# A change to a kernel

A Trainium2 kernel in raw Bass. Each change is traced through the code before it is run; then its result is given, and at the end why.

## The inputs

From the reference program:

~~~python
D_MODEL = 1024
BATCH = 1
SEQ = 256
DEPTH = 2
CTX_LEN = 256
GRID_W = 64
FOURIER_WIDTH = D_MODEL // 4
FOURIER_GROUPS = 4
FOURIER_GROUP_DIM = FOURIER_WIDTH // FOURIER_GROUPS
POOL_WINDOWS = (2, 4, 8, 16)
POOL_WIDTH = D_MODEL // 4
POOL_GROUP_DIM = POOL_WIDTH // len(POOL_WINDOWS)
HEAD_DIM = 64
Q_WIDTH = D_MODEL // 2
N_HEADS = Q_WIDTH // HEAD_DIM
N_KV_HEADS = N_HEADS // 4
GQA_GROUP = N_HEADS // N_KV_HEADS
KV_WIDTH = N_KV_HEADS * HEAD_DIM
ROPE_THETA = 10000.0
ROPE_AX_FREQS = HEAD_DIM // 4
Q_BLOCK = 128
N_BRANCHES = 3
OFF_P = FOURIER_WIDTH
OFF_Q = OFF_P + POOL_WIDTH
OFF_K = OFF_Q + Q_WIDTH
OFF_V = OFF_K + KV_WIDTH
OFF_G = OFF_V + KV_WIDTH
IN_COLS = OFF_G + N_BRANCHES * D_MODEL
PEER_HEADS = 8
PEER_KEYS = 128
PEER_EXPERTS = PEER_KEYS * PEER_KEYS
PEER_TOPK = 16
PEER_KEY_DIM = 128
PEER_QDIM = 2 * PEER_KEY_DIM
PEER_CHUNK = 128
EPS = 1e-6
MIX_WIDTH = 2 * D_MODEL
BLOCK = 128
SWA_HEADS = (MIX_WIDTH // 4) // HEAD_DIM
SWA_WINDOW = 128
def setup_inputs(seed=0):
    out = dict(first_inputs(seed))
    for name, value in second_inputs(seed + 1).items():
        if name != "x":
            out[name + "_2"] = value
    return out
def setup_inputs(seed=0):
    import zlib
    import numpy as np
    out = dict(_drawn_inputs(seed))
    spreads = {}
    factors = {'ctx': 2.732,
     'norm_mix': 4.743,
     'pool_scale': 6.209,
     'q_norm': 8.0,
     'k_norm': 8.0,
     'norm_ffn': 3.415,
     'swa_sinks_2': 8.0,
     'ssm_norm_w_2': 3.658,
     'norm_xq_w_2': 8.0,
     'norm_mem_w_2': 8.0}
    for name, (base, spread) in spreads.items():
        noise = np.random.default_rng([zlib.crc32(name.encode()), seed]).standard_normal(out[name].shape)
        drawn = base * np.exp(spread * noise) if base else spread * noise
        out[name] = jnp.asarray(drawn.astype(out[name].dtype))
    for name, factor in factors.items():
        out[name] = (out[name] * factor).astype(out[name].dtype)
    return out
~~~

## The kernel

This version passes the check below. Parts that the changes do not touch are left out, as marked.

~~~python
from contextlib import ExitStack
import numpy as np
import concourse.bass as bass
from concourse import mybir
from concourse.alu_op_type import AluOpType as ALU
ACT = mybir.ActivationFunctionType
F32 = mybir.dt.float32
U32 = mybir.dt.uint32
I32 = mybir.dt.int32
AX = mybir.AxisListType.X
P = 128
DM = 1024
KD = DM // P
# ... lines 14 to 19 left out
SLOT = 4096
TOPK = 16
PEER_HEADS = 8
PICKS = PEER_HEADS * TOPK
EXPERTS = 128 * 128
ROWS = 8
# ... lines 26 to 35 left out
        self.sem = nc.alloc_semaphore(name)
        self.total = 0
        self.base = 0
    def one(self, by=1):
        self.total += by
        return self.sem, by
    def at(self, n):
        return self.sem, self.base + n
# ... lines 44 to 69 left out
    row = (tok // 64).astype(np.float32)[:, None] * inv
# ... lines 71 to 81 left out
def build_kernel(nc, io, out):
    ctx = ExitStack()
    def area(name, cols, dt=F32):
        return nc.alloc_sbuf_tensor(name, [P, cols], dt)[:, :]
    ring = area("ring", 2 * SLOT)
    stream = area("stream", 4 * DM).rearrange("p (t d) -> p t d", t=4)
    turned = area("turned", KD * 512)
    turned_s = [turned[:, 2048 * s:2048 * s + 2048].rearrange("p (k t) -> p k t", k=KD) for s in range(2)]
    proj = area("proj", 9216)
    mixed = area("mixed", 4 * DM)
    mixed_v = mixed.rearrange("p (t d) -> p t d", t=4)
    lifted = area("lifted", 4096)
    gate_rows = area("gate_rows", 4 * DM)
    heads = area("heads", 4096)
# ... lines 96 to 108 left out
    psum = nc.alloc_psum_tensor("psum", [P, 8, 512], F32)
    ident, ones, iota16 = common[:, 0:128], common[:, 128:256], common[:, 256:272]
    def signal(name):
        return Signal(nc, name)
    products = signal("products")
    read_v, read_a = signal("read_v"), signal("read_a")
    step_v, step_a = signal("step_v"), signal("step_a")
    ready_v, ready_a, ready_g = signal("ready_v"), signal("ready_a"), signal("ready_g")
    packs_loaded = signal("packs_loaded")
    loaded = signal("loaded")
    stored = signal("stored")
# ... lines 120 to 125 stand in the diff
    every = [products, read_v, read_a, step_v, step_a, ready_v, ready_a, ready_g, loaded, stored]
    def open_stage():
        for s in every:
            s.base = s.total
    def chain(eng, step, ins):
        ins.then_inc(*step.one())
        eng.wait_ge(*step.now())
# ... lines 133 to 145 left out
        for b, (c0, c1) in enumerate(((0, 512), (512, 1024), (1024, 1280))):
            plan_block(("w_in", l, b), io["w_in"][l], c0, c1)
    def plan_merge(l, part):
        for cb, br, gates, branches in merge_jobs(part):
            c0 = 512 * cb
# ... lines 151 to 227 left out
    def slot_view(n):
        key, cols, parts = plan[n]
        k = parts[0][2].shape[1]
        place = lent if slot_of[n] == 2 else ring[:, slot_of[n] * SLOT:(slot_of[n] + 1) * SLOT]
        return place[:, 0:k * cols].rearrange("p (k n) -> p k n", k=k)
    def issue_loads(sp):
        while issued[0] < len(plan):
# ... lines 235 to 238 left out
            if slot_of[n] == 2 and gathers_ahead(n):
                if gathers_done[0] < gathers_ahead(n):
                    return
                sp.wait_ge(rows_used.sem, ROWS + gathers_ahead(n) * 4 * PICKS)
            if before is not None:
                sp.wait_ge(*used[before])
            for p0, np_, src in plan[n][2]:
                sp.dma_start(slot_view(n)[p0:p0 + np_, :, :], src).then_inc(landed[slot_of[n]].sem, 16)
# ... lines 247 to 251 left out
        return slot_view(n)
    def release(signal_=None):
# ... lines 254 to 259 stand in the diff
                host[0].advance(dve, us)
    def run_stage(tensor=None, vector=None, scalar=None, sync=None):
        if host[0]:
            return run_guest(host[0].block, tensor, vector, scalar, sync)
# ... lines 264 to 277 left out
    def run_guest(block, tensor, vector, scalar, sync):
        start = meeting.total
        def meet(eng):
            eng.drain()
            eng.sem_inc(*meeting.one())
            eng.wait_ge(meeting.sem, start + 3)
# ... lines 284 to 303 left out
    def setup_stage():
# ... lines 305 to 363 left out
        with nc.Block() as block:
# ... lines 365 to 369 left out
            def _(pe):
                pe.wait_ge(*packs_loaded.now())
                for a, rows in enumerate(heights):
                    pe.transpose(psum[:, a, 0:rows], row_packs[0:rows, a, :], ident[0:rows, 0:rows]).then_inc(*products.one())
            @block.vector
            def _(dve):
                dve.memset(soft, 0.0).then_inc(rows_used.sem, ROWS)
# ... lines 377 to 379 left out
                c0 = where["c"][0]
# ... lines 381 to 387 left out
            def _(act):
                act.wait_ge(*step_v.at(6))
                c0 = where["c"][0]
                act.activation(silu_c[:, 0:16], columns[:, c0:c0 + 16], ACT.Tanh, scale=0.5).then_inc(*step_a.one())
# ... lines 392 to 395 left out
    def gate_row(which, s):
        return gate_rows[:, (2 * which + s) * DM:(2 * which + s + 1) * DM]
    def ada_stage(l, sync=None):
        open_stage()
        mods_v = mods.rearrange("p (j s) -> p j s", s=2)
        cond = silu_c[:, 16:32].rearrange("p (k s) -> p k s", s=2)
        gain1, gain2 = (norm_cols[:, 16 * i:16 * i + 16].rearrange("p (k s) -> p k s", s=2) for i in range(2))
        diag = [soft[:, 128 * i:128 * i + 128] for i in range(4)]
# ... lines 404 to 414 stand in the diff
                w = take(pe, ("ada", l, b))
                if b >= 2:
                    pe.wait_ge(*ready_a.at(b - 1))
                for k in range(KD):
                    mm = pe.matmul(psum[0:2, b % 2, :], cond[:, k, :], w[:, k, :], start=k == 0, stop=k == KD - 1)
                mm.then_inc(*products.one())
                release()
                if b >= 1:
                    turn(pe, b - 1)
# ... lines 424 to 439 stand in the diff
                chain(dve, step_v, dve.scalar_tensor_tensor(
                    out=gain, in0=mods_v[:, 8 * m:8 * m + 8, :], scalar=1.0,
                    in1=g.unsqueeze(2).broadcast_to([P, 8, 2]), op0=ALU.add, op1=ALU.mult))
            for i, (w, s, k) in enumerate(gate_list):
                if i >= 4:
                    dve.wait_ge(*products.at(24 + i - 3))
                dve.tensor_scalar(diag[i % 4], ident, mods_v[:, 8 * (2 + 3 * w) + k, s:s + 1], None, ALU.mult).then_inc(*ready_v.one())
        def scalar(act):
            for b in range(12):
# ... lines 449 to 451 left out
                act.copy(rows, psum[0:2, b % 2, :]).then_inc(*ready_a.one())
# ... lines 453 to 459 stand in the diff
    def first_shift(which, k, s):
        j = (0 if which == 0 else 3) * 8 + k
# ... lines 462 to 473 left out
    def norm_stage(tiles, gain, shift, place=None, sync=None):
        open_stage()
        n = len(tiles)
        def scalar(act):
            for i, t in enumerate(tiles):
                act.activation(mixed_v[:, t, :], stream[:, t, :], ACT.Square,
                               accum_out=stats[:, t:t + 1]).then_inc(*ready_a.one())
            for g in range(1, 2 * n, 2):
# ... lines 482 to 486 left out
                ins.then_inc(*read_a.one())
        def vector(dve):
            for i0 in range(0, n, 2):
                t = tiles[i0]
                yield 5.0
                dve.wait_ge(*ready_a.at(i0 + 2))
# ... lines 493 to 496 left out
            for g in range(0, 2 * n, 2):
                yield 5.0
                dve.wait_ge(*products.at(g + 1))
                for q in range(4):
                    k, t = 4 * (g % 2) + q, tiles[g // 2]
                    ins = dve.tensor_scalar(turned_s[t // 2 if place is None else place][:, k, (t % 2) * P:(t % 2) * P + P], psum[:, g % 8, q * P:q * P + P],
                                            gain(k, t), shift(k, t) if shift else 0.0, ALU.mult, ALU.add)
                ins.then_inc(*read_v.one())
        def tensor(pe):
            for g in range(2 * n):
                t = tiles[g // 2]
                pe.wait_ge(*ready_v.at(g // 2 + 1))
                for q in range(4):
                    k = 4 * (g % 2) + q
                    mm = pe.transpose(psum[:, g % 8, q * P:q * P + P], mixed_v[:, t, k * P:k * P + P], ident)
                mm.then_inc(*products.one())
# ... lines 513 to 531 stand in the diff
                        ins = dve.tensor_scalar(dst, src, scale, None, ALU.mult) if scale != 1.0 else dve.tensor_copy(dst, src)
                    else:
                        ins = dve.tensor_scalar(dst, src, scale, None, ALU.mult)
                ins.then_inc(*read_v.one())
        def scalar(act):
# ... lines 537 to 543 stand in the diff
                ins.then_inc(*read_a.one())
# ... lines 545 to 550 stand in the diff
            for it in items:
                adding = isinstance(dst, tuple)
                groups.append((job, it, "v" if adding or (len(groups) % 2 == 0 and not beside) else "a"))
        order = {"v": 0, "a": 0}
        nth = []
# ... lines 556 to 558 left out
        def tensor(pe):
            g = 0
            for job in jobs:
                keys, kind, items, lhs, dst = job
# ... lines 563 to 567 left out
                k_total = sum(w.shape[1] for w in weights)
                k0 = 0
                for j, w in enumerate(weights):
# ... lines 571 to 586 stand in the diff
                    if j < len(weights) - 1:
                        mm.then_inc(*half_used.one())
# ... lines 589 to 593 left out
            if beside:
                pe.wait_ge(*read_a.at(nth[g - 7]))
                beside[2](pe, (g % 8, (g + 1) % 8))
        def vector(dve):
# ... lines 598 to 600 left out
            for g, (job, it, e) in enumerate(groups):
# ... lines 602 to 605 left out
                dst = job[4]
                if isinstance(dst, tuple):
# ... lines 608 to 617 stand in the diff
                else:
                    d = dst(it)
# ... lines 620 to 626 stand in the diff
                if e != "a":
# ... lines 628 to 630 left out
                d = job[4](it)
# ... lines 632 to 638 stand in the diff
    def normed(k, t):
        return turned_s[t // 2][:, k, (t % 2) * P:(t % 2) * P + P]
# ... lines 641 to 653 left out
    def branch_stage(l, s):
# ... lines 655 to 658 left out
        def tensor(pe):
            for u, ch in enumerate(units):
# ... lines 661 to 664 left out
                mm.then_inc(*products.one())
# ... lines 666 to 671 left out
                mm.then_inc(*products.one())
            for u, ch in enumerate(units):
                pe.wait_ge(*read_v.at(u + 1))
                pe.matmul(psum[:, 2 * u, 0:256], c_ch, turned_f[:, u, 0:256], start=True, stop=False)
                pe.matmul(psum[:, 2 * u, 0:256], s_ch, turned_f[:, u, 256:512], start=False, stop=True).then_inc(*products.one())
                pe.wait_ge(*read_a.at(u + 1))
                pe.matmul(psum[:, 2 * u + 1, 0:256], pool_blocks[:, (2 * l + ch) * P:(2 * l + ch + 1) * P], pooled[:, u, :],
                          start=True, stop=True).then_inc(*products.one())
        def vector(dve):
            for u in range(len(units)):
                yield 4.0
                dve.wait_ge(*products.at(2 * u + 1))
                dve.tensor_copy(turned_f[:, u, :], psum[:, 2 * u, :]).then_inc(*read_v.one())
            for u, ch in enumerate(units):
                dve.wait_ge(*products.at(2 * len(units) + 2 * u + 1))
                dve.tensor_copy(four_t[s][:, ch, :], psum[:, 2 * u, 0:256]).then_inc(*read_v.one())
        def scalar(act):
            for u in range(len(units)):
                act.wait_ge(*products.at(2 * u + 2))
                act.copy(pooled[:, u, :], psum[:, 2 * u + 1, 0:256]).then_inc(*read_a.one())
# ... lines 692 to 701 left out
    def rotate_work(l, tiles, base, cos, sin, axes, gains):
# ... lines 703 to 709 left out
        def vector(dve):
            for t in tiles:
# ... lines 712 to 736 left out
                if t < 2:
# ... lines 738 to 750 left out
                    chain(dve, step_v, dve.tensor_tensor(out=dst[:, 512:640], in0=a[:, 512:640], in1=b[:, 512:640],
                                                         op=ALU.add))
        return vector
    def attention_stage(units, temps, wide):
        open_stage()
        n = len(units)
        s_buf, p_buf, t_buf = ([temps[:, w * i:w * i + w] for i in range(i0, i0 + m)]
                               for i0, m, w in ((0, 2, wide), (2, 3, wide), (5, 2, wide)))
        def nth_product(i, what):
            count = 0
            for r in range(n + 3):
                for w, lag in ((0, 0), (1, 2), (2, 3)):
                    if 0 <= r - lag < n:
# ... lines 764 to 769 stand in the diff
            return 2 * i + 3 if i < n - 1 else 2 * n
        def tensor(pe):
            for i in range(n + 3):
                if i < n:
                    u = units[i]
                    if i >= 3:
                        pe.wait_ge(*ready_a.at(i - 2))
                    for j, (a, b) in enumerate(u["scores"]):
                        mm = pe.matmul(psum[:, i % 3, 0:u["keys"]], a, b, start=j == 0, stop=j == len(u["scores"]) - 1)
                    mm.then_inc(*products.one())
                if 0 <= i - 2 < n:
                    j = i - 2
                    pe.wait_ge(*ready_v.at(divided(j)))
                    if j >= 2:
                        pe.wait_ge(*read_a.at(j - 1))
                    for k in range(units[j]["keys"] // P):
                        mm = pe.transpose(psum[:, 3 + j % 2, k * P:k * P + P], p_buf[j % 3][:, k * P:k * P + P], ident)
                    mm.then_inc(*products.one())
                if i >= 3:
                    j = i - 3
                    pe.wait_ge(*read_a.at(j + 1))
                    if j >= 2:
# ... lines 792 to 798 stand in the diff
                            mm = pe.matmul(o, a, b, start=k == 0, stop=k == kt - 1)
                    mm.then_inc(*products.one())
        def vector(dve):
            for i in range(n + 4):
                if i < n:
                    u = units[i]
                    keys = u["keys"]
                    yield 7.0
                    dve.wait_ge(*products.at(nth_product(i, 0)))
                    src = psum[:, i % 3, 0:keys]
                    if u.get("mask") is not None:
                        dst = s_buf[i % 2][:, 0:keys]
                        if i >= 2:
                            dve.wait_ge(*ready_a.at(i - 1))
                        if u.get("shift") is not None:
                            chain(dve, step_v, dve.scalar_tensor_tensor(out=dst, in0=src, scalar=u["shift"], in1=u["mask"],
                                                                        op0=ALU.add, op1=ALU.add))
                        else:
                            chain(dve, step_v, dve.tensor_tensor(out=dst, in0=src, in1=u["mask"], op=ALU.add))
# ... lines 818 to 824 left out
                if 1 <= i <= n:
                    j = i - 1
                    keys = units[j]["keys"]
                    total, extra, inv = (soft[:, 4 * (j % 3) + q:4 * (j % 3) + q + 1] for q in (1, 2, 3))
                    dve.wait_ge(*ready_a.at(j + 1))
# ... lines 830 to 832 left out
                    dve.tensor_scalar(p_buf[j % 3][:, 0:keys], p_buf[j % 3][:, 0:keys], inv, None,
                                      ALU.mult).then_inc(*ready_v.one())
                if i >= 4:
# ... lines 836 to 843 stand in the diff
                if i < n:
                    u = units[i]
                    keys = u["keys"]
                    act.wait_ge(*ready_v.at(maxima(i)))
                    if i >= 3:
                        act.wait_ge(*products.at(nth_product(i - 3, 1)))
                    neg, total, extra = (soft[:, 4 * (i % 3) + q:4 * (i % 3) + q + 1] for q in range(3))
                    if u.get("sink") is not None:
                        act.activation(extra, u["sink"], ACT.Exp, bias=neg).then_inc(*step_a.one())
                    src = psum[:, i % 3, 0:keys] if u.get("mask") is None else s_buf[i % 2][:, 0:keys]
                    act.activation(p_buf[i % 3][:, 0:keys], src, ACT.Exp, bias=neg, accum_out=total).then_inc(*ready_a.one())
                if i >= 2:
                    j = i - 2
                    keys = units[j]["keys"]
                    act.wait_ge(*products.at(nth_product(j, 1)))
                    if j >= 2:
                        act.wait_ge(*products.at(nth_product(j - 2, 2)))
                    act.copy(t_buf[j % 2][:, 0:keys], psum[:, 3 + j % 2, 0:keys]).then_inc(*read_a.one())
# ... lines 862 to 867 stand in the diff
        sources = (four_t[s], pool_t[s], attn_t[s])
        tanh = [sims_area[:, 512 * i:512 * i + 512] for i in range(2)]
        tmp = sims_area[:, 1024:1536]
# ... lines 871 to 879 left out
        def tensor(pe):
            q = 0
            for cb, br, gates, branches in jobs:
                src = sources[br]
# ... lines 884 to 893 stand in the diff
                if branches:
# ... lines 895 to 901 stand in the diff
                q += 2
        def scalar(act):
            for q, ((_, _, gates, _), _) in enumerate(units):
                if not gates:
                    continue
# ... lines 907 to 913 stand in the diff
                yield 9.5
                next(others, None)
                kept = attention_gate[:, t % 2, 512 * cb:512 * cb + 512]
                if gates:
                    dve.wait_ge(*read_a.at(q + 1))
                if not branches:
                    dve.tensor_scalar(kept, tanh[q % 2], 1.0, None, ALU.add).then_inc(*read_v.one())
                    continue
# ... lines 922 to 928 stand in the diff
                    ins = dve.tensor_tensor(out=dst, in0=kept, in1=branch, op=ALU.mult)
                ins.then_inc(*read_v.one())
                dve.wait_ge(*read_v.now())
# ... lines 932 to 944 left out
    sims = sims_area.rearrange("p (t h n) -> p t h n", t=2, h=16)
    picks_u = area("picks_u", 4 * PICKS, U32).rearrange("p (t j) -> p t j", t=4)
    probs_g = area("probs_g", 4 * PICKS).rearrange("p (t j) -> p t j", t=4)
    def keys_stage(l, s):
        open_stage()
        nt = 2
        n_tok = P * nt
        keys_t = lifted[:, 2048 * s:2048 * s + 2048]
        qt = [proj[:, n_tok * i:n_tok * (i + 1)] for i in range(4)]
        def tensor(pe):
            w = take(pe, ("keys", l))
            for g in range(4):
                for q in range(4):
                    mm = pe.transpose(psum[:, g, q * P:q * P + P], w[:, 4 * g + q, :], ident)
                mm.then_inc(*products.one())
            release()
# ... lines 961 to 969 stand in the diff
                    release()
                if h >= 1:
                    dot(pe, h - 1)
# ... lines 973 to 982 stand in the diff
            for g in range(4):
                dve.wait_ge(*products.at(g + 1))
                dve.tensor_copy(keys_t[:, 512 * g:512 * g + 512], psum[:, g, :]).then_inc(*read_v.one())
            search, searched = search_work(dve, 2 * s), 0
            for h in range(16):
                yield 6.0
# ... lines 989 to 995 stand in the diff
                        next(search)
                        searched += 1
            for need in search_needs[searched:]:
                yield 7.0
                dve.wait_ge(*read_a.at(need + 1))
# ... lines 1001 to 1003 left out
            return 2 * h + 3 if h < 15 else 32
# ... lines 1005 to 1011 stand in the diff
    best = heads_hi[:, 0:256].rearrange("p (h k) -> p h k", h=16)
# ... lines 1013 to 1018 left out
    def sixteen(dve, searches):
        last = [None] * len(searches)
        for part in range(5):
            for i, (values, indices, src) in enumerate(searches):
# ... lines 1023 to 1025 left out
                if part in (0, 3):
                    ins = dve.max(values[:, span], src)
                elif part in (1, 4):
                    ins = dve.max_index(indices[:, span], values[:, span], src)
                else:
                    ins = dve.match_replace(src, values[:, span], src, -3e38)
                ins.then_inc(*step_v.one())
# ... lines 1033 to 1048 left out
    def topk_stage(l, t):
# ... lines 1050 to 1058 left out
        def vector(dve):
# ... lines 1060 to 1064 left out
            for side in range(2):
# ... lines 1066 to 1075 left out
                keys = best_i.rearrange("p (h s) k -> p h s k", s=2)[:, :, side, :]
# ... lines 1077 to 1090 left out
            dve.wait_ge(*ready_a.at(1))
# ... lines 1092 to 1096 left out
        def scalar(act):
            act.wait_ge(*ready_v.at(1))
            act.activation(probs_g[:, t, :], top, ACT.Exp).then_inc(*ready_a.one())
# ... lines 1100 to 1105 stand in the diff
            self.block, self.s = block, s
            self.phases = [(t, which) for t in (2 * s, 2 * s + 1) for which in range(2)]
            self.base = rows_used.total
# ... lines 1109 to 1117 left out
        def finish(self, dve):
            while self.row < len(self.phases) * PICKS:
                at = self.row % (2 * PICKS)
                left = min(stop - at for stop in (EARLY, PICKS, PICKS + LATE, 2 * PICKS) if stop > at)
                self.rows(dve, 1 if self.row % ROWS or PICKS <= at < PICKS + ROWS else left)
# ... lines 1123 to 1128 stand in the diff
            if which == 1 and j == LATE:
                self.weigh(dve, t, EARLY, PICKS)
            if n == 1:
                self.one_row(dve, t, which, self.row % ROWS, j, self.base + self.row, None)
            else:
                with dve.Fori(0, n // ROWS) as i:
                    for u in range(ROWS):
                        self.one_row(dve, t, which, u, j + u, self.base + self.row + u, i)
            self.row += n
# ... lines 1138 to 1143 stand in the diff
            if i is None:
                dve.wait_ge(gathered[u].sem, 16 * ((row - ROWS) // ROWS + 1))
                weight = dots[:, j:j + 1]
            else:
                dve.wait_ge(gathered[u].sem, step * 16 + 16 * ((row - ROWS) // ROWS + 1))
# ... lines 1149 to 1163 stand in the diff
            c = -2.0 * float(np.sqrt(2.0 / np.pi))
            shift = 1.5 * 2.0 ** 23
# ... lines 1166 to 1180 left out
            chain(dve, step_v, dve.tensor_scalar(cube, arg, 1.0, None, ALU.add))
            chain(dve, step_v, dve.reciprocal(arg, cube))
# ... lines 1183 to 1192 stand in the diff
        def gpsimd(pool):
            for ph in range(4):
                t, which = 2 * s + ph // 2, ph % 2
                if which == 0:
                    pool.wait_ge(picked.sem, picked0 + t % 2 + 1)
                for j in range(PICKS):
                    u = j % ROWS
                    pool.wait_ge(rows_used.sem, base + ph * PICKS + j - ROWS + 1)
                    pool.indirect_dma_start(
                        out=row_slots[u], out_offset=None, in_=tables_dram[which],
                        in_offset=bass.IndirectOffsetOnAxis(ap=picks_u[:, t, j:j + 1], axis=0),
                    ).then_inc(gathered[u].sem, 16)
        with nc.Block() as block:
            work = RowWork(block, s, [gelu_row[:, PICKS * i:PICKS * i + PICKS] for i in range(6)], row_us)
            block.gpsimd(gpsimd)
            if sync:
                block.sync(sync)
            host[0] = work
            for guest in guests:
                guest()
            host[0] = None
            @block.vector
            def _(dve):
                work.finish(dve)
            @block.sync
            def _(sp):
                issue_loads(sp)
                if stored.total:
                    sp.wait_ge(*stored.now())
        rows_used.total += PICKS * 4
        gathers_done[0] += 1
    def turn_heads(s, tiles):
        q_t, k_t = heads[:, 2048:3072].rearrange("p (c t) -> p c t", c=4), heads[:, 3072:3584]
        groups = []
# ... lines 1227 to 1262 left out
    def input_norm(l, tiles, place=None):
# ... lines 1264 to 1266 left out
        def lhs(k, t):
            return normed(k, t) if place is None else turned_s[place][:, k, (t % 2) * P:(t % 2) * P + P]
# ... lines 1269 to 1284 left out
    def mix_early(l):
        return [lambda: input_norm(l, [0, 1], 1), lambda: project(l, 0, False, 1), lambda: branch_stage(l, 0),
                lambda: rotate_stage(l, [0, 1], attention_base(0), cos1, sin1, 2, True),
                lambda: turn_heads(0, [0, 1]), lambda: merge_stage(l, 0, "early", 1)]
# ... lines 1289 to 1300 left out
    def first_block():
        ada_stage(0, lambda sp: sp.wait_ge(*loaded.now()))
        input_norm(0, [0, 1, 2, 3])
# ... lines 1304 to 1311 stand in the diff
                      + [lambda l=l: memory_stages(l) for l in range(DEPTH)], 1.2, load_second)
    upper = tables[:, 0:512].rearrange("p (k t) -> p k t", k=2)
# ... lines 1314 to 1334 left out
    def load_second(sp):
        sp.dma_start(tables[:, 0:2304], io["second"]).then_inc(*loaded.one(16))
        for t in range(2):
            sp.dma_start(stream[:, 2 + t, :], io["mem_2"][0, t * P:t * P + P, :]).then_inc(*loaded.one(16))
# ... lines 1339 to 1357 left out
        e, r, s, acc = (soft[:, 224 + 48 * i:272 + 48 * i].rearrange("p (t h) -> p t h", t=2) for i in range(4))
        a_row = soft[:, 416:432]
        cw, cb = where["conv_w_2"][0] + 48 * l, where["conv_b_2"][0] + 12 * l
        tanh = [heads[:, 256 * i:256 * i + 256] for i in range(4)]
# ... lines 1362 to 1444 left out
        groups = []
# ... lines 1446 to 1539 left out
        def gate(dve, j):
            t, i, y, g, th = gate_piece(j)
            dve.wait_ge(*step_a.at(j + 1))
            chain(dve, step_v, dve.scalar_tensor_tensor(out=th, in0=th, scalar=1.0, in1=g, op0=ALU.add, op1=ALU.mult))
            if i < 2:
                dve.scalar_tensor_tensor(out=y, in0=th, scalar=HALVED, in1=y, op0=ALU.mult, op1=ALU.mult)\
                   .then_inc(*step_v.one())
# ... lines 1547 to 1593 left out
        groups = []
# ... lines 1595 to 1677 left out
~~~

## The check

Each version is built for the chip and then run in the instruction-level simulator with its race detector on. The run must end, and the outputs must be finite and agree with the reference within bounds. A version can fail by a data race, a semaphore race, a deadlock, NaN or inf, wrong values, a read of memory that it has not written, or a refusal by the build. The simulator fills memory that was never written with NaN and refuses most reads of bytes that still belong to an earlier tile.

## Change 1, to the kernel above

~~~diff
--- before.py
+++ after.py
@@ -120,6 +120,7 @@
     landed = [signal(f"landed{i}") for i in range(RING)]
     gathered = [signal(f"gathered{i}") for i in range(ROWS)]
     rows_used = signal("rows_used")
+    first_halves = signal("first_halves")
     picked = signal("picked")
     half_used = signal("half_used")
     meeting = signal("meeting")
@@ -254,6 +255,8 @@
         used.append((signal_ or products).now())
     gather_count = [0]
     host = [None]
+    def banks():
+        return 6 if host[0] else 8
     def run_vector(vector, dve):
         for us in vector(dve) or ():
             if host[0]:
@@ -404,11 +407,12 @@
         streams = range(2) if l < DEPTH - 1 else range(1)
         gate_list = [(w, s, k) for w in range(2) for s in streams for k in range(KD)]
         rows = soft[0:2, 0:512]
+        turned_bank = banks() - 1
         def turn(pe, b):
             pe.wait_ge(*ready_a.at(b + 1))
             for c in range(4):
                 j = 4 * b + c
-                mm = pe.transpose(psum[:, 7, 2 * j:2 * j + 2], rows[:, c * P:c * P + P], ident[0:2, 0:2])
+                mm = pe.transpose(psum[:, turned_bank, 2 * j:2 * j + 2], rows[:, c * P:c * P + P], ident[0:2, 0:2])
             mm.then_inc(*products.one())
         def tensor(pe):
             for b in range(12):
@@ -424,16 +428,16 @@
             turn(pe, 11)
             for i in range(len(gate_list)):
                 pe.wait_ge(*ready_v.at(i + 1))
-                bank = (i // 4) % 7
-                if i // 4 >= 7 and i % 4 == 0:
-                    pe.wait_ge(*read_a.at(i // 4 - 6))
+                bank = (i // 4) % turned_bank
+                if i // 4 >= turned_bank and i % 4 == 0:
+                    pe.wait_ge(*read_a.at(i // 4 - turned_bank + 1))
                 pe.matmul(psum[:, bank, 128 * (i % 4):128 * (i % 4) + 128], ones, diag[i % 4],
                           start=True, stop=True).then_inc(*products.one())
         def vector(dve):
             yield 93.0
             dve.wait_ge(*products.at(24))
             bias = columns[:, where["ada_b"][0] + 48 * l:where["ada_b"][0] + 48 * l + 48]
-            chain(dve, step_v, dve.tensor_tensor(out=mods_v, in0=psum[:, 7, 0:96].rearrange("p (j s) -> p j s", s=2),
+            chain(dve, step_v, dve.tensor_tensor(out=mods_v, in0=psum[:, turned_bank, 0:96].rearrange("p (j s) -> p j s", s=2),
                                                  in1=bias.unsqueeze(2).broadcast_to([P, 48, 2]), op=ALU.add))
             for gain, m, name in ((gain1, 1, "norm_mix"), (gain2, 4, "norm_ffn")):
                 g = columns[:, where[name][0] + 8 * l:where[name][0] + 8 * l + 8]
@@ -453,7 +457,7 @@
             for q in range(len(gate_list) // 4):
                 act.wait_ge(*products.at(24 + 4 * q + 4))
                 w, s, k = gate_list[4 * q]
-                act.copy(gate_row(w, s)[:, P * k:P * k + 512], psum[:, q % 7, :]).then_inc(*read_a.one())
+                act.copy(gate_row(w, s)[:, P * k:P * k + 512], psum[:, q % turned_bank, :]).then_inc(*read_a.one())
         run_stage(tensor, vector, scalar, sync)
     def first_gain(which, k, s):
         return norm_cols[:, 16 * which + 2 * k + s:16 * which + 2 * k + s + 1]
@@ -513,19 +517,20 @@
         run_stage(tensor, vector, scalar, sync)
     def turn_stage(groups):
         open_stage()
+        nb = banks()
         def tensor(pe):
             for g, (sources, _) in enumerate(groups):
-                if g >= 8:
-                    pe.wait_ge(*(read_v if g % 2 == 0 else read_a).at((g - 8) // 2 + 1))
+                if g >= nb:
+                    pe.wait_ge(*(read_v if g % 2 == 0 else read_a).at((g - nb) // 2 + 1))
                 for q, src in enumerate(sources):
-                    mm = pe.transpose(psum[:, g % 8, q * P:q * P + P], src, ident)
+                    mm = pe.transpose(psum[:, g % nb, q * P:q * P + P], src, ident)
                 mm.then_inc(*products.one())
         def vector(dve):
             for g in range(0, len(groups), 2):
                 yield 3.0
                 dve.wait_ge(*products.at(g + 1))
                 for c0, w, dst, scale in groups[g][1]:
-                    src = psum[:, g % 8, c0:c0 + w]
+                    src = psum[:, g % nb, c0:c0 + w]
                     if len(dst.shape) == 3:
                         src = src.rearrange("p (a b) -> p a b", a=dst.shape[1])
                     if isinstance(scale, float):
@@ -537,7 +542,7 @@
             for g in range(1, len(groups), 2):
                 act.wait_ge(*products.at(g + 1))
                 for c0, w, dst, scale in groups[g][1]:
-                    src = psum[:, g % 8, c0:c0 + w]
+                    src = psum[:, g % nb, c0:c0 + w]
                     if len(dst.shape) == 3:
                         src = src.rearrange("p (a b) -> p a b", a=dst.shape[1])
                     ins = act.activation(dst, src, ACT.Copy, scale=scale)
@@ -545,6 +550,7 @@
         run_stage(tensor, vector, scalar)
     def linear_stage(jobs, beside=None, sync=None):
         open_stage()
+        nb = banks()
         groups = []
         for job in jobs:
             keys, kind, items, lhs, dst = job
@@ -571,16 +577,16 @@
                     pe.wait_ge(*landing[len(used)])
                     for q, it in enumerate(items):
                         b = g + q
-                        if j == 0 and b >= 8:
-                            pe.wait_ge(*(read_v if groups[b - 8][2] == "v" else read_a).at(nth[b - 8]))
+                        if j == 0 and b >= nb:
+                            pe.wait_ge(*(read_v if groups[b - nb][2] == "v" else read_a).at(nth[b - nb]))
                         for kk in range(w.shape[1]):
                             k, cols = k0 + kk, w.shape[2]
                             if kind == "rows":
-                                mm = pe.matmul(psum[:, b % 8, 0:cols], lhs(k, it), w[:, kk, :],
+                                mm = pe.matmul(psum[:, b % nb, 0:cols], lhs(k, it), w[:, kk, :],
                                                start=k == 0, stop=k == k_total - 1)
                             else:
                                 rhs = lhs(k, None)
-                                mm = pe.matmul(psum[:, b % 8, 0:rhs.shape[1]], w[:, kk, it * P:it * P + P], rhs,
+                                mm = pe.matmul(psum[:, b % nb, 0:rhs.shape[1]], w[:, kk, it * P:it * P + P], rhs,
                                                start=k == 0, stop=k == k_total - 1)
                         if j == len(weights) - 1:
                             mm.then_inc(*products.one())
@@ -608,10 +614,10 @@
                     _, gate, c0 = dst
                     x = stream[:, it, c0:c0 + 512]
                     if gate is None:
-                        dve.tensor_tensor(out=x, in0=psum[:, g % 8, :], in1=x, op=ALU.add).then_inc(*read_v.one())
+                        dve.tensor_tensor(out=x, in0=psum[:, g % nb, :], in1=x, op=ALU.add).then_inc(*read_v.one())
                     else:
                         tmp = heads[:, 2048 + 512 * (g % 4):2560 + 512 * (g % 4)]
-                        dve.tensor_tensor(out=tmp, in0=psum[:, g % 8, :], in1=gate(it)[:, c0:c0 + 512],
+                        dve.tensor_tensor(out=tmp, in0=psum[:, g % nb, :], in1=gate(it)[:, c0:c0 + 512],
                                           op=ALU.mult).then_inc(*read_v.one())
                         dve.wait_ge(*read_v.now())
                         dve.tensor_tensor(out=x, in0=tmp, in1=x, op=ALU.add).then_inc(*step_v.one())
@@ -620,7 +626,7 @@
                     scale = 1.0
                     if isinstance(d, tuple):
                         d, scale = d
-                    dve.tensor_scalar(d, psum[:, g % 8, 0:d.shape[1]], scale, None, ALU.mult).then_inc(*read_v.one())
+                    dve.tensor_scalar(d, psum[:, g % nb, 0:d.shape[1]], scale, None, ALU.mult).then_inc(*read_v.one())
         def scalar(act):
             others = beside[1](act) if beside else iter(())
             for g, (job, it, e) in enumerate(groups):
@@ -632,7 +638,7 @@
                 scale = 1.0
                 if isinstance(d, tuple):
                     d, scale = d
-                act.activation(d, psum[:, g % 8, 0:d.shape[1]], ACT.Copy, scale=scale).then_inc(*read_a.one())
+                act.activation(d, psum[:, g % nb, 0:d.shape[1]], ACT.Copy, scale=scale).then_inc(*read_a.one())
             for _ in others:
                 pass
         run_stage(tensor, vector, scalar, sync)
@@ -764,6 +770,9 @@
                         count += 1
                         if (r - lag, w) == (i, what):
                             return count
+        def product(j, mk):
+            c0 = 256 * (j % 2) + mk["c0"]
+            return psum[mk["p0"]:mk["p0"] + mk["np"], 5, c0:c0 + mk["w"]]
         def maxima(i):
             return 1 if i == 0 else 2 * i
         def divided(i):
@@ -792,7 +801,7 @@
                         pe.wait_ge(*read_v.at(j - 1))
                     kt = units[j]["keys"] // P
                     for mk in units[j]["outputs"]:
-                        o = psum[mk["p0"]:mk["p0"] + mk["np"], 5 + j % 2, mk["c0"]:mk["c0"] + mk["w"]]
+                        o = product(j, mk)
                         for k in range(kt):
                             probs, v = t_buf[j % 2][:, k * P:k * P + P], mk["values"](k)
                             a, b = (v, probs) if mk["turned"] else (probs, v)
@@ -836,8 +845,7 @@
                     j = i - 4
                     dve.wait_ge(*products.at(nth_product(j, 2)))
                     for mk in units[j]["outputs"]:
-                        ins = dve.tensor_copy(mk["dst"], psum[mk["p0"]:mk["p0"] + mk["np"], 5 + j % 2,
-                                                              mk["c0"]:mk["c0"] + mk["w"]])
+                        ins = dve.tensor_copy(mk["dst"], product(j, mk))
                     ins.then_inc(*read_v.one())
         def scalar(act):
             for i in range(n + 2):
@@ -862,6 +870,7 @@
         run_stage(tensor, vector, scalar)
     def merge_stage(l, s, part="all", place=None, beside=None):
         open_stage()
+        deep = banks() // 2
         tiles = [2 * s, 2 * s + 1]
         jobs = merge_jobs(part)
         place = s if place is None else place
@@ -884,10 +893,10 @@
                 if gates:
                     w = take(pe, ("gate", l, cb, br))
                     for i in range(2):
-                        if q + i >= 4:
-                            pe.wait_ge(*read_v.at(q + i - 3))
+                        if q + i >= deep:
+                            pe.wait_ge(*read_v.at(q + i - deep + 1))
                         for k in range(KD):
-                            mm = pe.matmul(psum[:, 2 * ((q + i) % 4), :], turned_s[place][:, k, i * P:i * P + P], w[:, k, :],
+                            mm = pe.matmul(psum[:, 2 * ((q + i) % deep), :], turned_s[place][:, k, i * P:i * P + P], w[:, k, :],
                                            start=k == 0, stop=k == KD - 1)
                         mm.then_inc(*products.one())
                     release()
@@ -895,7 +904,7 @@
                     w = take(pe, ("branch", l, cb, br))
                     for i in range(2):
                         for k in range(src.shape[1]):
-                            mm = pe.matmul(psum[:, 2 * ((q + i) % 4) + 1, :], src[:, k, i * P:i * P + P],
+                            mm = pe.matmul(psum[:, 2 * ((q + i) % deep) + 1, :], src[:, k, i * P:i * P + P],
                                            w[:, k, :], start=k == 0, stop=k == src.shape[1] - 1)
                         mm.then_inc(*products.one())
                     release()
@@ -907,7 +916,7 @@
                 act.wait_ge(*products.at(gate_at[q]))
                 if q >= 2:
                     act.wait_ge(*read_v.at(q - 1))
-                act.activation(tanh[q % 2], psum[:, 2 * (q % 4), :], ACT.Tanh, scale=0.5).then_inc(*read_a.one())
+                act.activation(tanh[q % 2], psum[:, 2 * (q % deep), :], ACT.Tanh, scale=0.5).then_inc(*read_a.one())
         def vector(dve):
             others = beside(dve) if beside else iter(())
             for q, ((cb, br, gates, branches), t) in enumerate(units):
@@ -922,7 +931,7 @@
                 dve.wait_ge(*products.at(branch_at[q]))
                 acc = mixed_v[:, t, 512 * cb:512 * cb + 512]
                 dst = acc if br == 0 else tmp
-                branch = psum[:, 2 * (q % 4) + 1, :]
+                branch = psum[:, 2 * (q % deep) + 1, :]
                 if gates:
                     ins = dve.scalar_tensor_tensor(out=dst, in0=tanh[q % 2], scalar=1.0, in1=branch, op0=ALU.add, op1=ALU.mult)
                 else:
@@ -961,9 +970,9 @@
             for h in range(16):
                 if h % 4 == 0:
                     w = take(pe, ("wq", l, h // 4))
-                pe.wait_ge(*read_v.at(max(4, 4 + h - 3)))
+                pe.wait_ge(*read_v.at(max(4, 4 + h - 2)))
                 for k in range(KD):
-                    mm = pe.matmul(psum[:, h % 4, 0:n_tok], w[:, k, (h % 4) * P:(h % 4) * P + P], turned_s[s][:, k, :],
+                    mm = pe.matmul(psum[:, h % 3, 0:n_tok], w[:, k, (h % 4) * P:(h % 4) * P + P], turned_s[s][:, k, :],
                                    start=k == 0, stop=k == KD - 1)
                 mm.then_inc(*products.one())
                 if h % 4 == 3:
@@ -973,10 +982,10 @@
             dot(pe, 15)
         def dot(pe, h):
             pe.wait_ge(*read_v.at(4 + h + 1))
-            if h >= 4:
-                pe.wait_ge(*read_a.at(h - 3))
+            if h >= 3:
+                pe.wait_ge(*read_a.at(h - 2))
             for i in range(nt):
-                mm = pe.matmul(psum[:, 4 + h % 4, i * P:i * P + P], qt[h % 4][:, i * P:i * P + P],
+                mm = pe.matmul(psum[:, 3 + h % 3, i * P:i * P + P], qt[h % 4][:, i * P:i * P + P],
                                keys_t[:, h * P:h * P + P], start=True, stop=True)
             mm.then_inc(*products.one())
         def vector(dve):
@@ -989,7 +998,7 @@
                 dve.wait_ge(*products.at(4 + (1 if h == 0 else 2 * h)))
                 if h >= 4:
                     dve.wait_ge(*products.at(4 + dots_at(h - 4)))
-                dve.tensor_copy(qt[h % 4], psum[:, h % 4, 0:n_tok]).then_inc(*read_v.one())
+                dve.tensor_copy(qt[h % 4], psum[:, h % 3, 0:n_tok]).then_inc(*read_v.one())
                 if h >= 3:
                     while searched < len(search_needs) and search_needs[searched] <= h - 2:
                         dve.wait_ge(*read_a.at(search_needs[searched] + 1))
@@ -1005,7 +1014,7 @@
         def scalar(act):
             for h in range(16):
                 act.wait_ge(*products.at(4 + dots_at(h)))
-                act.copy(sims[:, 0:nt, h, :], psum[:, 4 + h % 4, 0:n_tok].rearrange("p (t n) -> p t n", t=nt))\
+                act.copy(sims[:, 0:nt, h, :], psum[:, 3 + h % 3, 0:n_tok].rearrange("p (t n) -> p t n", t=nt))\
                    .then_inc(*read_a.one())
         run_stage(tensor, vector, scalar)
     heads_hi = heads[:, 2048:4096]
@@ -1100,6 +1109,7 @@
         run_stage(vector=vector, scalar=scalar)
     dots = area("dots", PICKS)
     EARLY, LATE = PICKS - 2 * ROWS, 2 * ROWS
+    kept_row = psum[:, 6:8, :].rearrange("p a b -> p (a b)")
     tables_dram = [io[n].rearrange("l n d -> (l n) d") for n in ("peer_u", "peer_v")]
     class RowWork:
         def __init__(self, block, s, scratch, row_us):
@@ -1123,6 +1133,8 @@
         def rows(self, dve, n):
             ph, j = divmod(self.row, PICKS)
             t, which = self.phases[ph]
+            if which == 0 and j == 0:
+                chain(dve, step_v, dve.tensor_copy(kept_row, mixed_v[:, t, :]))
             if which == 0 and j == EARLY:
                 dve.wait_ge(rows_used.sem, self.base + self.row)
                 self.weigh(dve, t, 0, EARLY)
@@ -1138,6 +1150,7 @@
             if self.row % PICKS == 0:
                 dve.wait_ge(rows_used.sem, self.base + self.row)
                 if which == 1:
+                    first_halves.total += PICKS
                     self.store(dve, t)
         def one_row(self, dve, t, which, u, j, row, i):
             step = 0 if i is None else i
@@ -1149,15 +1162,21 @@
                 weight = dots[:, bass.ds(step * ROWS + j, 1)]
             src = row_slots[u]
             if which == 0:
-                dve.scalar_tensor_tensor(out=src, in0=src, scalar=1.0, in1=mixed_v[:, t, :], op0=ALU.mult, op1=ALU.mult,
+                dve.scalar_tensor_tensor(out=src, in0=src, scalar=1.0, in1=kept_row, op0=ALU.mult, op1=ALU.mult,
                                          accum_out=weight).then_inc(rows_used.sem, 1)
             else:
-                acc = heads[:, DM * (u % 2):DM * (u % 2) + DM]
-                if i is None and j < 2:
-                    dve.tensor_scalar(acc, src, weight, None, ALU.mult).then_inc(rows_used.sem, 1)
+                acc = [kept_row[:, 512 * c:512 * c + 512] for c in range(2)]
+                part = [src[:, 512 * c:512 * c + 512] for c in range(2)]
+                if i is None and j == 0:
+                    dve.tensor_scalar(acc[0], part[0], weight, None, ALU.mult).then_inc(first_halves.sem, 1)
+                    dve.tensor_scalar(acc[1], part[1], weight, None, ALU.mult).then_inc(rows_used.sem, 1)
                     return
-                dve.wait_ge(rows_used.sem, row - 1 if i is None else step * ROWS + (row - 1))
-                dve.scalar_tensor_tensor(out=acc, in0=src, scalar=weight, in1=acc, op0=ALU.mult, op1=ALU.add)\
+                done = first_halves.total + j
+                dve.wait_ge(first_halves.sem, done if i is None else step * ROWS + done)
+                dve.scalar_tensor_tensor(out=acc[0], in0=part[0], scalar=weight, in1=acc[0], op0=ALU.mult, op1=ALU.add)\
+                   .then_inc(first_halves.sem, 1)
+                dve.wait_ge(rows_used.sem, row if i is None else step * ROWS + row)
+                dve.scalar_tensor_tensor(out=acc[1], in0=part[1], scalar=weight, in1=acc[1], op0=ALU.mult, op1=ALU.add)\
                    .then_inc(rows_used.sem, 1)
         def weigh(self, dve, t, c0, c1):
             cube, arg, n, f, poly, power, dots_, probs = (v[:, c0:c1] for v in self.scratch + [dots, probs_g[:, t, :]])
@@ -1183,10 +1202,9 @@
             chain(dve, step_v, dve.tensor_tensor(out=cube, in0=arg, in1=dots_, op=ALU.mult))
             chain(dve, step_v, dve.tensor_tensor(out=dots_, in0=cube, in1=probs, op=ALU.mult))
         def store(self, dve, t):
-            acc, other = heads[:, 0:DM], heads[:, DM:2 * DM]
-            chain(dve, step_v, dve.tensor_tensor(out=acc, in0=acc, in1=other, op=ALU.add))
-            chain(dve, step_v, dve.tensor_tensor(out=acc, in0=acc, in1=gate_row(1, t // 2), op=ALU.mult))
-            chain(dve, step_v, dve.tensor_tensor(out=stream[:, t, :], in0=stream[:, t, :], in1=acc, op=ALU.add))
+            gated = heads[:, 0:DM]
+            chain(dve, step_v, dve.tensor_tensor(out=gated, in0=kept_row, in1=gate_row(1, t // 2), op=ALU.mult))
+            chain(dve, step_v, dve.tensor_tensor(out=stream[:, t, :], in0=stream[:, t, :], in1=gated, op=ALU.add))
     def experts_stage(s, gelu_row, guests, row_us, sync=None):
         base, picked0 = rows_used.total, 2 * gather_count[0]
         gather_count[0] += 1
@@ -1304,8 +1322,8 @@
         for stage in mix_latents(0) + to_keys(0, 0) + [lambda: topk_stage(0, 0)]:
             stage()
         experts_stage(0, gate_row(0, 0), [lambda: topk_stage(0, 1)] + mix_context(0) + to_keys(0, 1)
-                      + [lambda: topk_stage(0, 2)], 1.62)
-        experts_stage(1, gate_row(0, 1), [lambda: topk_stage(0, 3), lambda: ada_stage(1)] + mix_early(1), 1.5)
+                      + [lambda: topk_stage(0, 2)], 1.4)
+        experts_stage(1, gate_row(0, 1), [lambda: topk_stage(0, 3), lambda: ada_stage(1)] + mix_early(1), 1.35)
         for stage in mix_late(1) + to_keys(1, 0) + [lambda: topk_stage(1, 0)]:
             stage()
         experts_stage(0, gate_row(0, 1), [lambda: topk_stage(1, 1), await_memory]
~~~

### Trace

1. Hunks in order.
- New signal `first_halves`, outside `every`.
- `banks()`: 6 for a guest stage, 8 otherwise.
- `ada_stage`: transpose bank 7 becomes `banks() - 1`; gate banks cycle modulo it.
- `turn_stage`, `linear_stage`: modulus 8 becomes `nb`, waits shifted.
- `attention_stage`: output banks `5 + j % 2` become bank 5, columns `256 * (j % 2) + c0`.
- `merge_stage`: depth 4 becomes `banks() // 2`.
- `keys_stage`: query banks `h % 3`, dot banks `3 + h % 3`, waits shifted.
- `kept_row`: PSUM banks 6 and 7, 1024 fp32 columns.
- `rows`, `one_row`, `store`: copy into `kept_row`, accumulation there in two halves, `first_halves.total += PICKS`.
- `row_us` constants: pacing.

2. `ada_stage` as guest, `turned_bank` = 5. Matmuls use banks 0 and 1, transposes bank 5, columns up to 96. With l = 1, `gate_list` has 16 entries, banks 0 to 3. With l = 0 (not a guest) there are 32 entries and modulus 7, as before: i = 28 waits `read_a.at(1)`. Bank 5 is never a gate bank in the guest case.

3. `turn_stage`, nb = 6. g = 6 waits `read_v.at(1)`, the copy of group 0 from bank 0; g = 7 waits `read_a.at(1)`, group 1. Six is even, so parity picks the right reader. `linear_stage` waits on `nth[b - nb]`, the previous user of bank `b % 6`.

4. `linear_stage` with `beside` keeps `pe.wait_ge(*read_a.at(nth[g - 7]))` and banks `(g % 8, (g + 1) % 8)`. In a guest this would mismatch modulus 6 and could reach banks 6 and 7. The callers that pass `beside` are left out. `norm_stage` keeps `g % 8`; the guest `input_norm(l, [0, 1], 1)` has g up to 3. `branch_stage` uses banks `2 * u + 1`; `units` is left out, as is `memory_stages`.

5. `merge_stage`, deep = 3. Unit q + i = 3 takes banks 0 and 1 after `read_v.at(1)`, which unit 0 posts after reading bank 1 and after `read_a.at(1)` for bank 0. The branch matmuls have no wait of their own, but they follow the gate wait on TensorE. Banks reach 5 at most.

6. `keys_stage`. Key transposes fill banks 0 to 3, copied with `read_v` 1 to 4. The copy into `qt` for h posts `read_v` 5 + h. Query h = 3 rewrites bank 0 and waits `max(4, 5)` = 5, the copy of h = 0; h = 15 waits 17, the copy of h = 12. `dot(0)` writes bank 3 after `read_v.at(5)`, above the key copy at 4. `dot(3)` waits `read_a.at(1)`; `dot(15)` waits 13, the copy of h = 12. All counts close.

7. `kept_row` operands. The VectorE writes fp32 to PSUM, a 4-byte dtype. Each `scalar_tensor_tensor` has one PSUM tensor input; `weight` is an SBUF pointer scalar. The Trainium skill, "Advanced Engine Details and Errata", says trn2 can read several banks in one instruction; for a VectorE write across two banks it gives no prohibition and no statement, so the 1024-column copy stays open. First write: the chained copy at `which == 0 and j == 0`, ahead of the first read. For the second tile, `store` ends in chained instructions that follow its read of `kept_row`.

8. Overwrite at phase 1, j = 0: the end of phase 0 waits `rows_used` at `base + 128`, so all reads of `kept_row` are done. `finish` issues single rows for `PICKS <= at < PICKS + ROWS`, which matches `i is None and j == 0`; the stepping in `advance` is left out.

9. `first_halves` counts. Row 0 posts total + 1; row j waits total + j; in the loop j already holds u and `step * ROWS` is added. Row 127 posts total + 128, then `total += PICKS`. The `rows_used` wait at `row` is met by row − 1's second half: `base` is `ROWS` after the setup's increment, and 128 rows later j = 0 of phase 1 posts base + 129, the value row base + 129 waits for.

10. Does the gather refill `src` too early? GpSimd waits `rows_used`, posted by the second half only. The first half of the same row reads `part[0]`, and the second half does not wait on `first_halves`. The same holds for `store`, which reads `acc[0]` of row 127 after only `dve.wait_ge(rows_used.sem, self.base + self.row)`. The VectorE queue is in order, and one instruction sits between that write and that read; whether the detector accepts a later instruction's increment as covering the earlier one is not shown. A possible race, met only in `experts_stage`.

11. Attention, bank 5. Before, unit j wrote bank `5 + j % 2`, so neighbours used different banks. Now TensorE writes unit j at columns 256·(j % 2) onward, and its waits are `read_a.at(j + 1)` and, for j ≥ 2, `read_v.at(j - 1)`. The printed `read_v` increment is one per unit, on its last output copy, so value j − 1 means the copy of unit j − 2 is done.
- j = 0 (i = 3): TensorE writes columns 0 onward. The VectorE at its i = 4 waits `nth_product(0, 2)` and copies them.
- j = 1 (TensorE i = 4): order is scores 4, transposes 2, product 1. Product 1 waits `read_a.at(2)` only.
- j = 2 waits `read_v.at(1)`, copy 0, while copy 1 is free to run in columns 256 onward.
- Last, j = n − 1 waits copy n − 3, with copy n − 2 unordered.

12. Is there an indirect order between copy 0 and product 1? Transposes 2 wait `ready_v.at(divided(2))` = 7. The VectorE posts maxima(i) then divided(i − 1) per trip: 1; 2, 3; 4, 5; 6, 7. Value 7 comes at i = 3, before copy 0 at i = 4. `read_a.at(2)` follows ScalarE's i = 3, which waits maxima(3) = 6 and the product of transposes 1. Neither depends on copy 0. In the other direction, copy 0 waits only for product 0, and its earlier waits at i = 4 are scores 4 and `ready_a.at(4)`, both before product 1. So for any n ≥ 2, the VectorE reads bank 5 while TensorE may write it.

13. Do the disjoint columns save it? The Trainium skill, "PSUM — Partial Sum Buffer", states that two engines on one bank and quadrant collide whether they touch the same bytes or disjoint columns, and that guarding goes by bank × quadrant. Different quadrants would be safe only if consecutive units used disjoint partitions. `p0`, `np`, `c0`, `w` are left out; for outputs that are not turned, the stationary operand is `probs`, 128 columns, so 128 partitions. Should `c0 + w` exceed 256, the halves overlap in bytes, also unordered, or pass column 512 at build time.

14. Forecast. The strongest finding is the unordered TensorE write and VectorE read of bank 5 in `attention_stage`, present on every unit pair and probably first met in `mix_latents(0)`, ahead of any expert rows. The partition ranges are unseen, which leaves some room. Behind it rank the half-row ordering of step 10 and the modulus-8 remnants of step 4, both races as well. A build refusal over the two-bank write is less likely. The expected outcome is a PSUM bank conflict reported as a data race.

Verdict before the run: it fails with a data race (chance of passing: 14 in 100).

### Result

The version failed with a data race.

~~~text
PsumBankConflict: PSUM bank conflict (core 0): DVE READ(psum) and the earlier PE WRITE(psum) both use PSUM bank 5, partitions 0-31, and nothing orders them: the earlier instruction is PE instruction #446 and engine DVE is only synchronized with PE instructions through #438.
Prior Instruction I-1446 :  PE Matmult out=[dt.float32@psum_set+2816:[[4096, 64], [1, 128]]] in=[dt.float32@proj_set+6528:[[9216, 128], [1, 128]], dt.float32@proj_set+2944:[[9216, 128], [1, 64]]] start_tensor_calc=False stop_tensor_calc=True tile_size=(128, 64) tile_position=(0, 0)  update:S[products]++1
Current Instruction I-1660 : DVE TensorCopy wait:S[products]>=116 out=[dt.float32@lifted_set+1024:[[4096, 64], [1, 128]]] in=[dt.float32@psum_set+2560:[[4096, 64], [1, 128]]]  update:S[read_v]++1
  Fil
~~~

## Trying a fix

Steps 11 to 13 found it. In the message, PE #446 writes `psum_set+2816`, bank 5 column 256, an odd unit's half; the DVE TensorCopy reads `+2560`, an even unit's. DVE is synchronized with PE only through #438. Each product must wait for its predecessor's copy.

~~~diff
--- before.py
+++ after.py
@@ -798,6 +798,6 @@
                     j = i - 3
                     pe.wait_ge(*read_a.at(j + 1))
-                    if j >= 2:
-                        pe.wait_ge(*read_v.at(j - 1))
+                    if j >= 1:
+                        pe.wait_ge(*read_v.at(j))
                     kt = units[j]["keys"] // P
                     for mk in units[j]["outputs"]:
~~~

`read_v.at(j)` means copies 0 to j − 1 are done. Copy j − 1 runs in VectorE trip j + 3, needing scores j + 3 and `ready_a.at(j + 3)`; TensorE issues those scores before product j, so no cycle closes. Copy j already waits for product j. Later `experts_stage` code may hide another fault: left-out `beside` callers or guests reaching banks 6 and 7, or the half-row ordering. That keeps the chance moderate. Chance of passing: 77 in 100.

The patched version passed the check.

The run confirms the wait: the patched version passed, though it was not run on a chip. The patch cures the fault and gives up the overlap of product j with copy j − 1, in guest and other stages alike. "Each product must wait for its predecessor's copy" holds only while neighbours share bank 5; separate banks would also do. Left-out `beside` callers decide whether `linear_stage`'s remaining `% 8` needs mending.

## Why change 1 failed

The rule is in the Trainium skill, "PSUM — Partial Sum Buffer": two engines that access one bank × quadrant at the same time collide, even at disjoint columns. Before the change, `5 + j % 2` gave neighbours separate banks, so `read_v.at(j - 1)`, the copy two units back, guarded every reuse of a bank. A chip would be harmed when the two overlap: `PSUM_COLLISION`, with wrong data possible in the read (not run).

The trace in hindsight. Steps 11 to 13 decided it. Step 12 leaves out the masked wait `ready_a.at(i - 1)` = 3, which `ready_a.at(4)` covers; its conclusion holds. Step 5 is false for a job without gates: the printed code gives its branch matmuls no gate wait of that job to follow. Step 13 left the shapes open, and the message fills them in: this pair's outputs are turned, 64 partitions by 128 columns, sharing partitions 0-31, with no byte overlap. The patched version keeps the `% 8` remnants of step 4, the two-bank write of step 7 and the half-row order of step 10, and the check reported none of them; a chip was not run. Steps 4 and 8 rested on left-out lines.

To carry over. When two alternating PSUM buffers are folded into column halves of one bank, check that the TensorE write of each unit is ordered against the VectorE read of the neighbouring unit; a wait on the reader two units back protects only separate banks or quadrants.
